# A change to a kernel

A Trainium2 kernel in Tile. Each change is traced through the code before it is run; then its result is given, and at the end why.

## The inputs

From the reference program:

~~~python
D_MODEL = 1024
BATCH = 1
SEQ = 512
DEPTH = 2
CHUNK = 64
N_A_LAYERS = DEPTH // 2
N_B_LAYERS = DEPTH - N_A_LAYERS
HEAD_DIM = 64
N_MIX_HEADS = (3 * D_MODEL // 4) // HEAD_DIM
D_MIX = N_MIX_HEADS * HEAD_DIM
N_MEM_HEADS = 4
D_MEMQ = D_MODEL - D_MIX
N_MEM = 256
LORA_W = 64
LORA_A = 64
LORA_V = 32
LORA_G = 128
LN_X_EPS = 64e-5
RMS_EPS = 1e-6
LEFT_CHUNKS = 8
BAND = (LEFT_CHUNKS + 1) * CHUNK
PAD_LEN = LEFT_CHUNKS * CHUNK
REL_CLIP = 256
REL_TABLE = CHUNK + REL_CLIP
D_FF = 256 * ((8 * D_MODEL // 3 + 255) // 256)
CONV_W = 3
kernel_name = 'hybrid_rwkv7_chunkattn_yoco_mem'
~~~

The reference program's inputs, by name, type and shape:

~~~text
x: float32 [1, 512, 1024]
mem: float32 [1, 256, 1024]
mem_norm: float32 [1024]
ln1: float32 [2, 1024]
ln2: float32 [2, 1024]
w_out: float32 [2, 1024, 1024]
w_mem_kv: float32 [2, 1024, 512]
ffn_in: float32 [2, 1024, 5632]
ffn_conv: float32 [2, 3, 2816]
ffn_conv_b: float32 [2, 2816]
ffn_out: float32 [2, 2816, 1024]
a_w_in: float32 [1, 1024, 2560]
a_mu_rkv: float32 [1, 3, 768]
a_mu_x: float32 [1, 3, 1024]
a_w0: float32 [1, 768]
a_w1: float32 [1, 1024, 64]
a_w2: float32 [1, 64, 768]
a_a0: float32 [1, 768]
a_a1: float32 [1, 1024, 64]
a_a2: float32 [1, 64, 768]
a_g1: float32 [1, 1024, 128]
a_g2: float32 [1, 128, 768]
a_k_k: float32 [1, 768]
a_k_a: float32 [1, 768]
a_r_k: float32 [1, 12, 64]
a_lnx_w: float32 [1, 768]
a_lnx_b: float32 [1, 768]
a_mu_v: float32 [0, 1024]
a_v0: float32 [0, 768]
a_v1: float32 [0, 1024, 32]
a_v2: float32 [0, 32, 768]
ln_kv: float32 [1024]
w_kv: float32 [1024, 1536]
b_w_in: float32 [1, 1024, 1024]
b_rel: float32 [1, 12, 320]
ln_f: float32 [1024]
~~~

## The kernel

This version passes the check below. Parts that the changes do not touch are left out, as marked.

~~~python
import math
from contextlib import ExitStack
import numpy as np
import concourse.bass as bass
import concourse.tile as tile
from concourse import mybir
from concourse._compat import with_exitstack
F32 = mybir.dt.float32
F32R = mybir.dt.float32r
AF = mybir.ActivationFunctionType
ALU = mybir.AluOpType
AX = mybir.AxisListType
I32 = mybir.dt.int32
PSUM = bass.MemoryType.PSUM
P = 128
S = 512
KD = 8
NPAIR = 6
NFF = 22
NMEM = 256
NCH = 8
RMS_EPS = 1e-6
LN_X_EPS = 64e-5
_VEC = [
# ... lines 25 to 33 left out
VOFF = {}
# ... lines 35 to 38 left out
NVEC = _o
_CST = [("ident", 128), ("ones_d", 2), ("blk1", 128), ("blkc", 128), ("hs1", 2), ("hsm", 2),
        ("m1", 128), ("i64", 64), ("x0", 128)]
COFF = {}
# ... lines 43 to 46 left out
NCST = _o
# ... lines 48 to 50 left out
    def put(name, a):
        o, n = COFF[name]
        c[:, o:o + n] = a
    i = np.arange(P)
    same = (i[:, None] // 64) == (i[None, :] // 64)
# ... lines 56 to 69 left out
def weave(gens, tc=None):
    live = [[g[0], float(g[1]), 0.0, 0.0, g[2] if len(g) > 2 else 0, None] for g in gens]
    now = 0.0
    while live:
        free = [e for e in live if e[5] is None or e[5]()]
        ready = [e for e in free if e[3] <= now]
        if not ready:
            now = min(e[3] for e in free)
            continue
        e = min(ready, key=lambda x: x[2] / x[1])
        e[5] = None
        try:
# ... lines 82 to 86 left out
        if callable(y):
            e[5] = y
            continue
        cost, wait = y if isinstance(y, tuple) else (y, 0)
        now += cost
        e[2] += cost
        e[3] = now + wait
@with_exitstack
def trunk_kernel(ctx, tc, A, out):
    nc = tc.nc
    PE, V, SC, GP = nc.tensor, nc.vector, nc.scalar, nc.gpsimd
    cp = ctx.enter_context(tc.tile_pool(name="cp", bufs=1))
    wp = ctx.enter_context(tc.tile_pool(name="wp", bufs=3))
    dp = ctx.enter_context(tc.tile_pool(name="dp", bufs=1, space=bass.MemoryType.DRAM))
    banks = {}
    def open_banks(stack, **n):
        for k, b in n.items():
            banks[k] = stack.enter_context(tc.tile_pool(name="ps" + k, bufs=b, space=PSUM))
    open_banks(ctx, D=2)
    cst = cp.tile([P, NCST], F32, name="cst")
    vec = cp.tile([P, NVEC], F32, name="vec")
    r1h = cp.tile([P, KD, S], F32R, name="r1h", tag="r1h")
    r1l = cp.tile([P, KD, S], F32R, name="r1l", tag="r1l")
    acc = cp.tile([P, S], F32, name="acc")
    rho = cp.tile([P, S], F32, name="rho")
    rc = cp.tile([P, 4], F32, name="rc")
    def C(name, lo=0, n=None):
        o, w = COFF[name]
        return cst[:, o + lo:o + lo + (w if n is None else n)]
    def Vc(name, i):
        return vec[:, VOFF[name][0] + i:VOFF[name][0] + i + 1]
    def ps_d(shape=(P, S)):
        return banks["D"].tile(list(shape), F32, name="psd", tag="psd")
    def ps_s(shape=(P, S)):
        return banks["S"].tile(list(shape), F32, name="pss", tag="pss")
    def ps_l(shape=(P, S)):
        return banks["L"].tile(list(shape), F32, name="psl", tag="psl")
    def ps_f():
        return banks["F"].tile([P, S], F32, name="psf", tag="psf")
    def ups():
        return ps_s((P, 8, 64))
    def open_tmp(stack, n):
        banks["tmp"] = stack.enter_context(tc.tile_pool(name="ep", bufs=n))
    def tmp(dt=F32, shape=(P, S)):
        return banks["tmp"].tile(list(shape), dt, name="tmp", tag="tmp")
    lo_on = [0]
    def split_w(raw, n, src=None):
        hi = wp.tile([P, 1024], F32R, name="whi", tag="whi")
        lo = wp.tile([P, 1024], F32R, name="wlo", tag="wlo")
        SC.copy(hi[:, :n], raw)
        if src is not None:
            SC.activation(lo[:, :n], raw, AF.Copy, scale=-1.0)
            GP.dma_start(lo[:, :n], src, accum_op=ALU.add)
        else:
            V.tensor_tensor(lo[:, :n], raw, hi[:, :n], op=ALU.subtract)
        return hi, lo
    def load_w(src, n=1024, lo=None):
        raw = wp.tile([P, 1024], F32, name="wraw", tag="wraw", bufs=2)
        nc.sync.dma_start(raw[:, :n], src)
        return split_w(raw[:, :n], n, src if (lo_on[0] if lo is None else lo) else None)
    def mm3(ps, wh, wl, ah, al, start, stop):
        PE.matmul(ps, wh, ah, start=start, stop=False)
        PE.matmul(ps, wh, al, start=False, stop=False)
        PE.matmul(ps, wl, ah, start=False, stop=stop)
    K8 = list(range(8))
    dense_at = [None]
    def behind_dense():
        return tc.issue_after(dense_at[0].ins)
    def dense(ps, units, act, order=None, start=True, stop=True):
        ks = [(w, j, k) for w, kk in units for j, k in enumerate(kk)]
        if order is not None:
            ks = [next(q for q in ks if q[2] == k) for k in order]
        for n, ((wh, wl), j, k) in enumerate(ks):
            ah, al = act(k)
            PE.matmul(ps, wh[:, j * P:(j + 1) * P], ah, start=start and n == 0, stop=False)
            dense_at[0] = PE.matmul(ps, wh[:, j * P:(j + 1) * P], al, start=False, stop=False)
            yield 432
        for n, ((wh, wl), j, k) in enumerate(ks):
            dense_at[0] = PE.matmul(ps, wl[:, j * P:(j + 1) * P], act(k)[0], start=False,
                                    stop=stop and n == len(ks) - 1)
            if n % 2 or n == len(ks) - 1:
                yield 432 if n % 2 else 216
    def run(g):
        for y in g:
            assert not callable(y) or y()
    def pair_of(h_, l_):
        return lambda k: (h_[:, k], l_[:, k])
    def split_to(h_, l_, src):
        SC.copy(h_, src)
        V.tensor_tensor(l_, src, h_, op=ALU.subtract)
    def rsqrt_small(pool, a, n):
        r = pool.tile([P, 8], F32, name="rsq", tag="rsq")
        q = pool.tile([P, 8], F32, name="rsq2", tag="rsq2")
        V.tensor_scalar(r[:, :n].bitcast(I32), a.bitcast(I32), -0.5, 1597463007.0, op0=ALU.mult, op1=ALU.add)
        for _ in range(3):
            V.tensor_tensor(q[:, :n], r[:, :n], r[:, :n], op=ALU.mult)
            V.scalar_tensor_tensor(q[:, :n], q[:, :n], -0.5, a, op0=ALU.mult, op1=ALU.mult)
            V.scalar_tensor_tensor(r[:, :n], q[:, :n], 1.5, r[:, :n], op0=ALU.add, op1=ALU.mult)
        return r
    def norm_tile(src, m, gain, h_, l_):
        sq = acc if m == 0 else tmp()
        SC.activation(sq[:], src, AF.Square)
        if m:
            V.tensor_tensor(acc[:], acc[:], sq[:], op=ALU.add)
        if gain is not None:
            scaled_split(src, m, gain, h_, l_)
    def scaled_split(src, m, gain, h_, l_):
        return (SC.activation(h_[:, m], src, AF.Copy, scale=Vc(gain, m)),
                V.scalar_tensor_tensor(l_[:, m], src, Vc(gain, m), h_[:, m], op0=ALU.mult, op1=ALU.subtract))
    norm_at = [None]
    def norm_steps(acc_, rho_, n=4, rc_=None, tied=False):
        if tied:
            yield 0, 3000
        ps = ps_s()
# ... lines 201 to 203 left out
        a = cp.tile([P, 8], F32, name="rha", tag="rha")
# ... lines 205 to 209 left out
        bc = tmp()
        norm_at[0] = V.tensor_copy(bc[:, :n * P].rearrange("p (t c) -> p t c", c=P), r[:, :n].unsqueeze(2).to_broadcast([P, n, P]))
        pt = ps_s()
        for t in range(n):
# ... lines 214 to 216 left out
    def norm_rho(*args):
        run(norm_steps(*args))
    def mem_attention(l, score, cost, dst, pr_tile, pt_tile):
        prs, pts = {}, {}
        def rows(f, hh):
            st = cp.tile([P, 16], F32, name="mst", tag="mst", bufs=2)
# ... lines 223 to 239 left out
        def turn(f, hh):
            for kt in range(2):
                ps = ps_s()
                for qt in range(4):
                    o = (qt % 2) * 256 + kt * P
                    PE.transpose(ps[:, qt * P:(qt + 1) * P], prs[f, hh, qt // 2][:, o:o + P], C("ident"))
                yield 430
                t_ = pts[f, hh, kt] = pt_tile(f, hh, kt)
                SC.copy(t_, ps[:])
        def values(f):
            pso = ps_s()
            for kt in range(2):
                for hh in range(2):
                    hs = slice(hh * 64, hh * 64 + 64)
                    PE.matmul(pso[hs, :], vm[l][:, kt, (f * 2 + hh) * 64:(f * 2 + hh + 1) * 64], pts[f, hh, kt],
                              start=kt == 0, stop=kt == 1)
            yield 1720
            dst(f, pso)
        for f in range(2):
            for hh in range(2):
                yield from rows(f, hh)
                n = f * 2 + hh
                if n > 0:
                    yield from turn((n - 1) // 2, (n - 1) % 2)
                if n == 2:
                    yield from values(0)
        yield from turn(1, 1)
        yield from values(1)
    def mem_cost(score):
        return 2 * (2 * (2 * score + 2 * 430) + 1720)
    def out_ahead(l, act, order, n, pre):
        for m in range(n):
            w = load_w(A["w_out"][l, m])
            ps = ps_d()
            pre.append((w, ps))
            yield from dense(ps[:], [(w, K8)], act, order=order, stop=False)
    def out_proj(l, act, gain, h_, l_, xT, order, pre=(), done=()):
        for m in range(KD):
            if m < len(pre):
                w, ps = pre[m]
                run(dense(ps[:], [(w, K8)], act, order=[k for k in order if k not in done], start=False))
            else:
                w = load_w(A["w_out"][l, m])
                ps = ps_f() if m in (2, 3) else ps_d()
                run(dense(ps[:], [(w, K8)], act, order=order))
            V.tensor_tensor(xT[:, m], xT[:, m], ps[:], op=ALU.add)
            norm_tile(xT[:, m], m, gain, h_, l_)
    PLAIN_RAW, BY_SEVEN = 6, (6, 7, 8, 10, 11, 12, 14, 15, 16, 18, 19)
    T1, T3, T2, T4 = range(4)
    def normed(k4, l, hp, xT, Nh, Nl, Mh, Ml):
        x2 = [tmp() for _ in range(2)]
        for u in range(2):
            k = k4 + 4 * u
            V.scalar_tensor_tensor(x2[u][:], xT[:, k], Vc(f"ln2_{l}", k), rho[:], op0=ALU.mult, op1=ALU.mult)
            split_to(Nh[:, k], Nl[:, k], x2[u][:])
        q = lambda i: x2[i // 2][:, i % 2 * 256:i % 2 * 256 + 256]
        su = hp.tile([P, 7, S], F32, name="raw", tag="raw", bufs=2)[:].rearrange("p a s -> p (a s)")[:, 0:1024]
        s_ = [su[:, i * 256:(i + 1) * 256] for i in range(4)]
        V.tensor_tensor(s_[T1], q(1), q(0), op=ALU.subtract)
        V.tensor_tensor(s_[T3], q(1), q(3), op=ALU.subtract)
        V.tensor_tensor(s_[T2], q(3), s_[T1], op=ALU.subtract)
        V.tensor_tensor(s_[T4], q(2), s_[T2], op=ALU.subtract)
        split_to(*(t[:, 2 * k4:2 * k4 + 2].rearrange("p a s -> p (a s)") for t in (Mh, Ml)), su)
    def ffn(l, hp, U, M, N, new_u, xT, after, last=None):
        (Uh, Ul), (Mh, Ml), (Nh, Nl) = U, M, N
        sp = hp.tile([P, 7, S], F32, name="sp", tag="sp")
        hid32 = {j: sp[:, j] for j in range(6)}
        def conv(g, j):
            c = tmp()
            SC.activation(c[:], g, AF.Identity, scale=Vc(f"cw2_{l}", j), bias=Vc(f"cb_{l}", j))
            conv_rest(c, g, j)
            return c
        def conv_rest(c, g, j):
            V.scalar_tensor_tensor(c[:, 1:S], g[:, 0:S - 1], Vc(f"cw1_{l}", j), c[:, 1:S], op0=ALU.mult, op1=ALU.add)
            V.scalar_tensor_tensor(c[:, 2:S], g[:, 0:S - 2], Vc(f"cw0_{l}", j), c[:, 2:S], op0=ALU.mult, op1=ALU.add)
            SC.activation(c[:], c[:], AF.Gelu)
        def plain(j, act, normed_):
            wg = load_w(A["ffn_in"][l, j, 0])
            wv = load_w(A["ffn_in"][l, j, 1])
            pg = ps_f()
            run(dense(pg[:], [(wg, K8)], act))
            pv = ps_f()
            run(dense(pv[:], [(wv, K8)], act))
            if normed_:
                c = conv(pg[:], j)
                V.tensor_tensor(hid32[j], pv[:], c[:], op=ALU.mult)
                return
            g = tmp()
            V.tensor_tensor(g[:], pg[:], rho[:], op=ALU.mult)
            c = conv(g[:], j)
            v = tmp()
            V.tensor_tensor(v[:], pv[:], rho[:], op=ALU.mult)
            V.tensor_tensor(hid32[j], v[:], c[:], op=ALU.mult)
        XN = lambda k0, h: [tuple(t[:, k0 + k, h * 256:h * 256 + 256] for t in (Nh, Nl)) for k in range(4)]
        XT = lambda i: [tuple(t[:, 2 * k + i // 2, i % 2 * 256:i % 2 * 256 + 256] for t in (Mh, Ml)) for k in range(4)]
        def prod(ps, w, x):
            (wh, wl), o = w
            for k in range(4):
                for n in range(2):
                    PE.matmul(ps, wh[:, o + k * P:o + k * P + P], x[k][n], start=k == n == 0, stop=False)
            for k in range(4):
                PE.matmul(ps, wl[:, o + k * P:o + k * P + P], x[k][0], start=False, stop=k == 3)
        def seven(j):
            raw = hp.tile([P, 7, S], F32, name="raw", tag="raw", bufs=2)
            g_, v_ = A["ffn_in"][l, j, 0], A["ffn_in"][l, j, 1]
            G1, S2, V2, G2, S3, S1, V1 = range(7)
            S4 = V1
            for o, src in ((V1, v_[:, 0:S]), (G1, g_[:, 0:S]), (V2, v_[:, S:2 * S]), (G2, g_[:, S:2 * S])):
                nc.sync.dma_start(raw[:, o], src)
            V.tensor_tensor(raw[:, S3:S1 + 1], raw[:, G1:V2 + 1:2], raw[:, V1:V1 + 1].to_broadcast([P, 2, S]), op=ALU.add)
            V.tensor_tensor(raw[:, S2], raw[:, S1], raw[:, G1], op=ALU.add)
            two = lambda o: split_w(raw[:, o:o + 2].rearrange("p a s -> p (a s)"), 1024)
            w_g1s2, w_s3s1, w_v2g2 = two(G1), two(S3), two(V2)
            V.tensor_tensor(raw[:, S4], raw[:, S2], raw[:, G2], op=ALU.add)
            w_s4 = split_w(raw[:, S4], S)
            h1, h2 = slice(0, 256), slice(256, 512)
            f1, f2, f3, f4 = (ps_f() for _ in range(4))
            g, c, v = tmp(), tmp(), tmp()
            prod(f1[:, h1], (w_g1s2, 0), XN(0, 0))
            SC.copy(g[:, h1], f1[:, h1])
            prod(f2[:, h1], (w_g1s2, S), XT(T2))
            V.tensor_tensor(g[:, h2], g[:, h1], f2[:, h1], op=ALU.subtract)
            prod(f1[:, h2], (w_s3s1, 0), XT(T3))
            V.tensor_tensor(c[:, h1], f1[:, h2], g[:, h2], op=ALU.subtract)
            prod(f3[:, h2], (w_s3s1, S), XT(T1))
            prod(f3[:, h1], (w_v2g2, 0), XT(T4))
            V.tensor_tensor(g[:, h2], g[:, h2], f3[:, h2], op=ALU.subtract)
            V.tensor_tensor(v[:].rearrange("p (a s) -> p a s", a=2), c[:, h1].unsqueeze(1).to_broadcast([P, 2, 256]),
                            f3[:].rearrange("p (a s) -> p a s", a=2), op=ALU.add)
            prod(f4[:, h1], (w_v2g2, S), XN(4, 0))
            prod(f4[:, h2], (w_s4, 0), XN(4, 1))
            V.tensor_tensor(g[:], g[:], f4[:], op=ALU.add)
            SC.activation(c[:], g[:], AF.Identity, scale=Vc(f"cw2_{l}", j), bias=Vc(f"cb_{l}", j))
            conv_rest(c, g[:], j)
            V.tensor_tensor(hid32[j], v[:], c[:], op=ALU.mult)
        hid = {}
        def halves(j, h, lo):
            hid[j] = h, lo
            split_to(h, lo, hid32[j])
        for j in range(PLAIN_RAW):
            plain(j, pair_of(Uh, Ul), False)
            if j < 4:
                normed(j, l, hp, xT, Nh, Nl, Mh, Ml)
        u32 = [new_u(i, F32) for i in range(2)]
        for j in range(6, NFF):
            hid32[j] = u32[(j - 6) // 8][:, (j - 6) % 8]
        for j in range(PLAIN_RAW, NFF):
            if j in BY_SEVEN:
                seven(j)
            else:
                plain(j, pair_of(Nh, Nl), True)
            if j == NFF - 2:
                hl = [hp.tile([P, 7, S], F32R, name="hl", tag="raw", bufs=2) for _ in range(2)]
                for k in range(8, 15):
                    halves(k, hl[0][:, k - 8], hl[1][:, k - 8])
        for k in range(8):
            halves(k, Mh[:, k], Ml[:, k])
        uh = new_u(0, F32R)
        sl = hp.tile([P, 7, S], F32R, name="sl", tag="sp")
        for k in range(15, NFF):
            halves(k, uh[:, k - 15], sl[:, k - 15])
        for m in range(KD):
            us = []
            for lo, n in ((8, 7), (0, 8), (15, 7)):
                us.append((load_w(A["ffn_out"][l, m][:, lo * P:(lo + n) * P], n * P), list(range(lo, lo + n))))
            if m == KD - 1 and last is not None:
                last(us, lambda k: hid[k])
                break
            ps = ps_d()
            run(dense(ps[:], us, lambda k: hid[k]))
            V.tensor_tensor(xT[:, m], xT[:, m], ps[:], op=ALU.add)
            after(m)
    top, bot = slice(0, 64), slice(64, 128)
    HS = (top, bot)
    actx = ExitStack()
    open_banks(actx, S=4, L=2)
    open_tmp(actx, 6)
    lp = actx.enter_context(tc.tile_pool(name="lp", bufs=1))
    kmT0 = lp.tile([P, 2, NMEM], F32, name="kmT0")
    vm0 = lp.tile([P, 2, 256], F32, name="vm0")
    vm = {0: vm0}
    kv1 = dp.tile([2, P, 2, 256], F32, name="kv1", tag="kv1")
    gsh = lp.tile([P, S], F32R, name="gsh")
    gsl = lp.tile([P, S], F32R, name="gsl")
    zw = lp.tile([P, S], F32R, name="zw")
    E = lp.tile([P, NCH, 65], F32, name="E")
    Tt3 = lp.tile([P, 3, NCH, 64], F32, name="Tt3")
    Tts = [Tt3[:, n_] for n_ in range(3)]
    om = lp.tile([P, 18], F32, name="om")
    blk1 = lp.tile([P, P], F32R, name="blk1")
    zs = lp.tile([P, S], F32R, name="zs")
    kneg = lp.tile([P, 6], F32, name="kneg")
    oka, kah = (lp.tile([P, 6], F32, name=n_) for n_ in ("oka", "kah"))
    aw0h = lp.tile([P, 12], F32, name="aw0h")
    Xs = [lp.tile([P, 8, 16], F32, name="Xs" + "ab"[n_]) for n_ in range(2)]
    kp = actx.enter_context(tc.tile_pool(name="kp", bufs=1))
    def kt_(name, shape=(P, S), bufs=None, dt=F32):
        if bufs is None:
            return kp.tile(list(shape), dt, name=name, tag=name)
        return kp.tile(list(shape), dt, name=name, tag=name, bufs=bufs)
    def flat(t, n):
        return t[:].rearrange("p a b c -> p (a b c)").rearrange("p (m s) -> p m s", m=n)
    def bc8(ap):
        return ap.unsqueeze(1).to_broadcast([P, 8, 64])
    def lora_load(idx):
        raw = wp.tile([P, 1024], F32, name="wraw", tag="wraw", bufs=2)
        nc.sync.dma_start(raw[:], A["lora"][idx])
        return raw
    nc.sync.dma_start(vec[:, 0:24], A["vec"][:, 0:24])
    xs = [Tt3[:, 0:2].rearrange("p m c t -> p m (c t)"),
          kt_("MQ", (P, 8, 128))[:].rearrange("p a b -> p (a b)").rearrange("p (m s) -> p m s", m=2)]
    xs += [flat(kt_("AR", (P, NCH, 2, 64), bufs=2), 2) for _ in range(2)]
    lraw = wp.tile([P, 1024], F32, name="wraw", tag="wraw", bufs=2)
    for m in range(KD):
        nc.sync.dma_start(xs[m // 2][:, m % 2], A["xT"][:, m])
        if m in (0, 2):
            u = slice(m * 256, m * 256 + 512)
            nc.sync.dma_start(lraw[:, u], A["lora"][0][:, u])
    nc.sync.dma_start(vec[:, 24:], A["vec"][:, 24:])
    kraw = wp.tile([P, 1024], F32, name="wraw", tag="wraw", bufs=2)
    nc.sync.dma_start(kraw[:], A["wA"][1])
    nc.sync.dma_start(cst, A["cst"])
    zeros = tmp()
    GP.memset(zeros[:, 0:256], 0.0)
    idle = ps_d()
    for _ in range(6):
        PE.matmul(idle[:, 0:256], zeros[:, 0:P], zeros[:, 0:256], start=True, stop=True)
    GP.memset(acc[:, 0:1], 0.0)
    SC.activation(acc[:, 0:1], acc[:, 0:1], AF.Tanh)
    GP.memset(E[:, :, 0:1], 1.0)
    hact = pair_of(r1h, r1l)
    mh, ml = (flat(kt_("ML", (P, 2, NCH, 192), bufs=2), 12)[:, 0:8].bitcast(F32R) for _ in range(2))
    macc = kt_("W", (P, 8, 64))[:].rearrange("p c t -> p (c t)")
    mrc = lp.tile([P, 4], F32, name="mrc")
    def lora_split(idx, raw, parts=1):
        hi, lo = zip(*((wp.tile([P, 1024], F32R, name="whi", tag="whi"), wp.tile([P, 1024], F32R, name="wlo", tag="wlo"))
                       for _ in range(2)))
        mraw = flat(kt_("KB", (P, NCH, 3, 64), bufs=2), 1)[:, 0, 0:1024]
        r3 = raw[:].rearrange("p (k f) -> p k f", k=8)
        m3 = mraw.rearrange("p (k f) -> p k f", k=8)
        n = 8 // parts
        for k in range(0, 8, n):
            s = slice(k * P, (k + n) * P)
            SC.copy(hi[0][:, s], raw[:, s])
            yield
            for nm, f0, f1 in ([("mux_w", 0, 64), ("mux_a", 64, 128)] if idx == 0 else [("mux_g", 0, 128)]):
                o = VOFF[nm][0] + k
                V.tensor_tensor(m3[:, k:k + n, f0:f1], r3[:, k:k + n, f0:f1],
                                vec[:, o:o + n].unsqueeze(2).to_broadcast([P, n, f1 - f0]), op=ALU.mult)
            SC.copy(hi[1][:, s], mraw[:, s])
            yield
        V.tensor_tensor(lo[0][:], raw[:], hi[0][:], op=ALU.subtract)
        V.tensor_tensor(lo[1][:], mraw, hi[1][:], op=ALU.subtract)
        yield list(zip(hi, lo))
    ls = lora_split(0, lraw, 2)
    for m in range(KD):
# ... lines 496 to 498 left out
    with tc.issue_after(last_x[0].ins), tc.issue_after(last_x[1].ins):
        lw = next(ls)
        kw = split_w(kraw[:], 1024)
        for m in range(KD):
            sq = acc if m == 0 else tmp()
# ... lines 504 to 518 left out
    for t_ in Tts:
        for h in range(2):
            GP.memset(t_[h * 64 + 32:h * 64 + 64, :, 0:32], 0.0)
    def lora_pair(idx, w, wm):
        pa, pb = ps_l(), ps_l()
        two = dense(pa[:], [(w, K8)], hact), dense(pb[:], [(wm, K8)], hact)
        for n in (0, 0, 1, 1) + (0, 1) * 6 + (0,) * 4 + (1,) * 4 if idx == 0 else (0,) * 12 + (1,) * 12:
            yield next(two[n])
        b_ = tmp()
        V.tensor_tensor(b_[:], pb[:], rho[:], op=ALU.mult)
        z = tmp()
        V.tensor_tensor(z[:], pa[:], rho[:], op=ALU.mult)
        V.tensor_tensor(z[:], z[:], b_[:], op=ALU.subtract)
        V.tensor_tensor(z[:, 1:S], z[:, 1:S], b_[:, 0:S - 1], op=ALU.add)
        if idx == 0:
            SC.activation(z[0:64, :], z[0:64, :], AF.Tanh)
            SC.copy(zw[0:64, :], z[0:64, :])
            SC.copy(zs[64:128, :], z[64:128, :])
            V.tensor_tensor(zw[64:128, :], z[0:64, :], zw[0:64, :], op=ALU.subtract)
            V.tensor_tensor(zs[0:64, :], z[64:128, :], zs[64:128, :], op=ALU.subtract)
        else:
            SC.activation(z[:], z[:], AF.Tanh, scale=0.5)
            V.tensor_scalar(z[:], z[:], 0.5, 0.5, op0=ALU.mult, op1=ALU.add)
            split_to(gsh[:], gsl[:], z[:])
    def mem_kv():
        for l in range(2):
# ... lines 545 to 551 left out
            for u in range(2):
                wh, wl = load_w(A["w_memv"][l, u])
                for j in range(4):
                    k = u * 4 + j
                    for t in range(2):
                        ws = slice(j * 256, (j + 1) * 256)
                        ts = slice(t * P, (t + 1) * P)
                        pt = ps[t][:, :256]
                        PE.matmul(pt, mh[:, k, ts], wh[:, ws], start=k == 0, stop=False)
                        PE.matmul(pt, ml[:, k, ts], wh[:, ws], start=False, stop=False)
                        PE.matmul(pt, mh[:, k, ts], wl[:, ws], start=False, stop=k == 7)
                    yield 650
            for t in range(2):
                SC.activation(vm_[:, t], ps[t][:, :256], AF.Copy, scale=mrc[:, t:t + 1])
            if l:
                nc.sync.dma_start(kv1[0], km)
                nc.sync.dma_start(kv1[1], vm_)
    MEMKV_COST = 2 * (16 * 648 + 8 * 650) + 600
    def c3(ap):
        return ap.rearrange("p (c t) -> p c t", c=NCH)
    I64 = COFF["i64"][0]
    def head_rsqrt(sq, sel, fix, bank, tied=False):
        ps = bank()
# ... lines 575 to 581 left out
        bc = tmp()
        V.tensor_copy(bc[:].rearrange("p (g c) -> p g c", c=64), r[:].unsqueeze(2).to_broadcast([P, 8, 64]))
        pt = bank()
        for t in range(4):
            PE.transpose(pt[:, t * P:(t + 1) * P], bc[:, t * P:(t + 1) * P], C("ident"))
        yield pt
    U = [(c, h, HS[h], HS[1 - h]) for c in range(NCH) for h in range(2)]
    MC = 16 * 80
    d2s = [dp.tile([2, 8, 2, 4, NCH, 32], F32, name="d2" + "ab"[n_], tag="d2" + "ab"[n_]) for n_ in range(2)]
    def prepare(i, T):
        weight = lambda j: load_w(A["wA"][i * 3 + j], lo=i > 1 or (i == 1 and j == 2))
        if i:
            T["w"] = weight(1)
        wa = kt_("wa", (P, 2, P))
        for h in range(2):
            nc.sync.dma_start(wa[HS[h]], A["wa2"][i].rearrange("p (a f) -> p a f", a=2))
        wah = kt_("wah", (P, 2, P), dt=F32R)
        wal = kt_("wal", (P, 2, P), dt=F32R)
# ... lines 600 to 607 left out
        sig = tmp()
        SC.activation(sig[:], pz[:], AF.Tanh, scale=0.5, bias=aw0h[:, 6 + i:7 + i])
        V.tensor_scalar(sig[:], sig[:], 0.5, 0.5, op0=ALU.mult, op1=ALU.add)
        th = kt_("a")
        SC.activation(th[:], pa[:], AF.Tanh, scale=0.5, bias=aw0h[:, i:i + 1])
        def proj(j, nm, nxt):
            w = T.pop("w")
            if nxt is not None:
                T["w"] = weight(nxt)
            ps = ps_d()
            yield from dense(ps[:], [(w, K8)], hact)
            p_ = tmp()
            V.tensor_tensor(p_[:], ps[:], rho[:], op=ALU.mult)
            d = kt_("v", bufs=2) if nm == "v" else kt_("krv", bufs=2)
            SC.activation(d[:], p_[:], AF.Copy, scale=om[:, j * 6 + i:j * 6 + i + 1])
            V.scalar_tensor_tensor(d[:, 1:S], p_[:, 0:S - 1], Vc("mu_" + nm, i), d[:, 1:S], op0=ALU.mult, op1=ALU.add)
            T[nm] = d
        dE = kt_("dE", (P, NCH), bufs=3)
        Ei = kt_("Ei")
        KB = kt_("KB", (P, NCH, 3, 64), bufs=2)
        AR = kt_("AR", (P, NCH, 2, 64), bufs=2)
# ... lines 629 to 632 left out
        def decay():
            cum = tmp()
            V.tensor_tensor_scan(cum[:], acc[:], sig[:], 0.0, op0=ALU.mult, op1=ALU.add)
            SC.activation(E[:, :, 1:65], c3(cum[:]), AF.Exp, scale=-math.exp(-0.5))
            SC.copy(dE[:], E[:, :, 64])
            SC.activation(Ei[:], cum[:], AF.Exp, scale=math.exp(-0.5))
            yield 0
        def keys():
            k = T["k"]
            SC.activation(kn[:], k[:], AF.Copy, scale=kneg[:, i:i + 1])
            sq = tmp()
            SC.activation(sq[:], kn[:], AF.Square)
            hr = head_rsqrt(sq, "hs1", lambda o, p: V.tensor_scalar(o, p, 1e-24, None, op0=ALU.max), ps_s, i < NPAIR - 1)
            yield next(hr)
            pr_ = next(hr)
# ... lines 648 to 652 left out
            f = tmp()
            SC.activation(f[:], th[:], AF.Identity, scale=kah[:, i:i + 1], bias=oka[:, i:i + 1])
            V.tensor_tensor(kh[:], k[:], f[:], op=ALU.mult)
            T["keys"] = V.tensor_tensor(KB[:, :, 0, :], c3(kh[:]), c3(Ei[:]), op=ALU.mult)
# ... lines 657 to 661 left out
            d1 = dp.tile([2, 4, NCH, 16, 16], F32, name="d1", tag="d1", bufs=2)
            for u in range(4):
                rw = slice(u * 32, u * 32 + 32)
                SC.copy(Lc[rw], psl[rw, :, u % 2 * 32:u % 2 * 32 + 32])
                for b_ in range(2):
                    o = u * 32 + b_ * 16
                    nc.sync.dma_start(d1[b_, u].rearrange("c i s -> i c s"), Lc[o:o + 16, :, b_ * 16:b_ * 16 + 16])
            T["scores"] = pe, SC.copy(KB[:, :, 2, :], KB[:, :, 0, :])
            Lr = kt_("Lr", (P, 16, 16))
            for g in range(2):
                for b_ in range(2):
                    o = g * 64 + b_ * 32
                    nc.sync.dma_start(Lr[o:o + 32], d1[b_].rearrange("u c i s -> (u c) i s"))
            X, X0 = Xs[i % 2], C("x0").rearrange("p (m i) -> p m i", i=16)
            for q in range(15):
                k, n = q // 2 + 1, 15 - q
                L1 = Lr[:, q + 1:, q:q + 1]
                if q == 0:
                    u = kt_("Xu", (P, 120))
                    uv = u[:].rearrange("p (m i) -> p m i", i=15)
                    V.tensor_tensor(uv, L1.rearrange("p i o -> p o i").to_broadcast([P, 8, 15]),
                                    X0[:, :, 0:1].to_broadcast([P, 8, 15]), op=ALU.mult)
                    V.tensor_tensor(X[:, :, 1:], X0[:, :, 1:], uv, op=ALU.add)
                    continue
# ... lines 686 to 691 left out
                uv = u[:, 0:k * n].rearrange("p (m i) -> p m i", i=n)
                V.tensor_tensor(uv, L1.rearrange("p i o -> p o i").to_broadcast([P, k, n]),
                                X[:, 0:k, q:q + 1].to_broadcast([P, k, n]), op=ALU.mult)
                V.tensor_tensor(X[:, 0:k, q + 1:], X[:, 0:k, q + 1:], uv, op=ALU.add)
            d2 = d2s[i % 2]
            for g in range(2):
                for b_ in range(2):
                    o = g * 64 + b_ * 32
                    nc.sync.dma_start(d2[b_, :, g, :, :, b_ * 16:b_ * 16 + 16].rearrange("m u c i -> (u c) m i"),
                                      X[o:o + 32])
            Tc = kt_("Tc", (P, NCH, 32))
            for u in range(4):
                T["sent"] = nc.sync.dma_start(Tc[u * 32:u * 32 + 32], d2[:, :, :, u].rearrange("b m g c i -> (b m g) c i"))
            T.update(Lc=Lc, Tc=Tc)
            yield MC
# ... lines 707 to 721 left out
        at = {1: decay(), n0: kk, n0 + 3: kk, n0 + 6: kk, n0 + 8: bo}
# ... lines 723 to 732 left out
    PREP_COST = 24 * 648 + 860 + 700 + 430 + MC + 430
    def front(i, T, nxt=None):
        v, KB, AR, Tt, Lc, Tc = c3(T["v"][:]), T["KB"], T["AR"], T["Tt"], T["Lc"], T["Tc"]
        ML = kt_("ML", (P, 2, NCH, 192), bufs=2)
        for c4 in range(2):
# ... lines 738 to 743 left out
            for h in range(2):
                V.tensor_tensor(ML[:, h, c4 * 4:c4 * 4 + 4, 0:128], ps[h][:],
                                C("m1").unsqueeze(1).to_broadcast([P, 4, 128]), op=ALU.mult)
            yield 1000
        Rq = kt_("Rq", (P, 8, 64), bufs=2)
        SC.copy(Rq[:], AR[:, :, 1, :])
        VT = kt_("VT", (P, 3, NCH, 64), bufs=2)
        def rows_kb():
            ps = [ups(), ups()]
            for c in range(8):
                for h in range(2):
                    PE.transpose(ps[h][:, c], KB[HS[h], c, 1 - h:3 - h].rearrange("p s t -> p (s t)"),
                                 cst[HS[h], I64:I64 + 64])
            for h in range(2):
                SC.copy(ML[:, h, :, 128:192], ps[h][:])
        def rows_av():
            ps = [ups(), ups()]
            for c in range(8):
                for h in range(2):
                    PE.matmul(ps[h][HS[h], c], AR[HS[h], c, 0], cst[HS[h], I64:I64 + 64], start=True, stop=True)
                for h in range(2):
                    PE.matmul(ps[h][HS[1 - h], c], v[HS[h], c], C("blkc", h * 64, 64)[HS[h]], start=True, stop=True)
            for h in range(2):
                SC.copy(VT[:, h], ps[h][:])
# ... lines 768 to 771 left out
        if nxt is not None:
            yield lambda: "scores" in nxt
        else:
            yield 0, 9000
        def tied():
            order = ExitStack()
            for ins in (dense_at[0],) if nxt is None else (nxt["keys"], *nxt["scores"]):
                order.enter_context(tc.issue_after(ins.ins))
            return order
# ... lines 781 to 785 left out
        ps = ps_s((P, 8, 16))
# ... lines 787 to 795 left out
        Y = kt_("Y", (P, NCH, 16))
        with tied():
            SC.copy(Y[:], ps[:])
            for u in range(4):
                rw = slice(u * 32, u * 32 + 32)
                tt = SC.copy(Tt[rw, :, u % 2 * 32:u % 2 * 32 + 32], Tc[rw])
                if nxt is None and u == 0:
                    tc.keep_in_program_order(tt)
        yield 200, 600
        ps = ps_s((P, 8, 16))
# ... lines 806 to 816 left out
    FRONT_COST = 2 * 1000 + 1000 + 3 * 800
    def own_tiles():
        return (kt_("W", (P, 8, 64)), kt_("MQ", (P, 8, 128)), kt_("X", (P, 8, 32)), kt_("Tl", (P, NCH, 32)),
                kt_("g2h", (P, P), dt=F32R), kt_("g2l", (P, P), dt=F32R), ps_l)
    def other_tiles():
        ar = kt_("AR", (P, NCH, 2, 64), bufs=2)[:].rearrange("p c s t -> p (c s t)")
        part = lambda o, n: ar[:, o:o + 8 * n].rearrange("p (c t) -> p c t", c=8)
        mq = kt_("KB", (P, NCH, 3, 64), bufs=2)[:].rearrange("p c s t -> p (c s t)")[:, 0:1024]
        mq = mq.rearrange("p (c t) -> p c t", c=8)
        g = kt_("Lr", (P, 2, P), dt=F32R)
        return part(0, 64), mq, part(512, 32), part(768, 32), g[:, 0], g[:, 1], ps_d
    def back(i, T, dst, tiles=own_tiles, go=None):
        Rq, dE, bon, ML, VT, Tt = (T[n] for n in ("Rq", "dE", "bon", "ML", "VT", "Tt"))
        W, MQ, X5, Tl, g2h, g2l, bank = tiles()
        for lo in (slice(0, 32), slice(64, 96)):
            V.transpose(Tl[lo], Tt[lo, :, 0:32])
        ps = ups()
        for c, h, ap, vp in U:
            lo, hi_ = slice(h * 64, h * 64 + 32), slice(h * 64 + 32, h * 64 + 64)
            PE.matmul(ps[hi_, c, 0:32], ML[lo, h, c, 32:64], Tl[lo, c], start=True, stop=True,
                      tile_position=(h * 64, h * 64 + 32))
        for h in range(2):
# ... lines 839 to 841 left out
        ps = ups()
# ... lines 843 to 846 left out
        ps = ups()
        for c, h, ap, vp in U:
            lo, hi_ = slice(h * 64, h * 64 + 32), slice(h * 64 + 32, h * 64 + 64)
            PE.matmul(ps[lo, c, 0:32], X5[hi_, c], Tt[hi_, c, 32:64], start=True, stop=True,
                      tile_position=(h * 64 + 32, h * 64))
        for h in range(2):
            lo = slice(h * 64, h * 64 + 32)
            SC.copy(Tt[lo, :, 32:64], ps[lo, :, 0:32])
        yield 650, 400
        for c4 in (slice(0, 4), slice(4, 8)):
# ... lines 857 to 866 left out
        for c4 in (slice(0, 4), slice(4, 8)):
            ps = ps_s((P, 4, 128))
            for c in range(c4.start, c4.stop):
                for h in range(2):
                    PE.matmul(ps[HS[h], c % 4], W[HS[h], c], ML[HS[h], h, c, 64:192], start=True, stop=True)
            V.tensor_tensor(MQ[:, c4, 64:128], ps[:, :, 64:128], C("i64").unsqueeze(1).to_broadcast([P, 4, 64]), op=ALU.add)
            V.tensor_tensor(MQ[:, c4, 0:64], ps[:, :, 0:64], Rq[:, c4], op=ALU.add)
            yield 1100
        g2 = tmp(F32, (P, P))
        nc.sync.dma_start(g2, A["g2"][i])
        psg = ups()
        for c, h, ap, vp in U:
            PE.matmul(psg[ap, c], ML[:, h, c, 128:192], VT[:, h, c], start=True, stop=True)
        V.tensor_tensor(G, psg[:], dE[:].unsqueeze(2).to_broadcast([P, NCH, 64]), op=ALU.mult)
        SC.copy(St[:, 1], G[:, 0])
        yield MC
# ... lines 883 to 903 left out
        tc.keep_in_program_order(SC.copy(g2h[:], g2[:]))
        V.tensor_tensor(g2l[:], g2[:], g2h[:], op=ALU.subtract)
        yield 0, 1700
        hr = head_rsqrt(sq, "hsm", lambda o, p: V.tensor_scalar(o, p, LN_X_EPS, None, op0=ALU.add), ps_s)
        yield next(hr)
        pr_ = next(hr)
# ... lines 910 to 913 left out
        V.tensor_tensor(yc[:], yc[:], pr_[:], op=ALU.mult)
        SC.activation(yc[:], yc[:], AF.Identity, scale=Vc("lnx_w", i), bias=Vc("lnx_b", i))
        V.tensor_tensor(yc[:], yc[:], bon[:], op=ALU.add)
        dst(i, yc, pg)
        yield 1080
    BACK_COST = 2 * 650 + 2 * MC + 4 * 1100 + 1700 + 6 * 150 + 7 * 150 + 700 + 1080
    mixd = dp.tile([4, P, S], F32, name="mixd", tag="mixd")
    def dst_mix(i, yc, pg):
        V.tensor_tensor(yc[:], yc[:], pg[:], op=ALU.mult)
        if i < 4:
            nc.sync.dma_start(mixd[i], yc[:])
        else:
            split_to(r1h[:, i], r1l[:, i], yc[:])
    def q_mem(src, act, qm):
        for f in range(2):
            w = load_w(src(f))
            ps = ps_d()
            yield from dense(ps[:], [(w, K8)], act)
            V.scalar_tensor_tensor(qm[f], ps[:], 0.125, rho[:], op0=ALU.mult, op1=ALU.mult)
    def dst_mem(f, pso):
        SC.copy(r1h[:, 6 + f], pso[:])
        V.tensor_tensor(r1l[:, 6 + f], pso[:], r1h[:, 6 + f], op=ALU.subtract)
    def flush_mix():
        for m in range(4):
            t_ = tmp()
            with tc.issue_after(Ts[NPAIR - 1]["sent"].ins):
                nc.sync.dma_start(t_[:], mixd[m])
            split_to(r1h[:, m], r1l[:, m], t_[:])
            yield 1
    def chain(*gs_):
        for g in gs_:
            yield from g
    def lora_one():
        with tc.issue_after(norm_at[0].ins):
            *_, lw_ = lora_split(1, lora_load(1))
        yield from lora_pair(1, *lw_)
    lora0 = lora_pair(0, *lw)
    for _ in range(20):
# ... lines 952 to 954 left out
    norm_rho(acc, rho[:])
    GP.memset(acc[:], 1.0)
    GP.memset(acc[:, 0:S:64], 0.0)
    run(lora0)
    first = prepare(0, Ts[0])
    for _ in range(5):
        next(first)
    memT = [flat(kt_("AR", (P, NCH, 2, 64), bufs=2), 4) for _ in range(2)]
    for u in range(2):
        nc.sync.dma_start(memT[u], A["memT"][:, 4 * u:4 * u + 4])
    with tc.issue_after(norm_at[0].ins):
        for m in range(KD):
# ... lines 967 to 970 left out
        for m in range(KD):
            src = memT[m // 4][:, m % 4]
            SC.activation(mh[:, m], src, AF.Copy, scale=Vc("mem_norm", m))
            V.scalar_tensor_tensor(ml[:, m], src, Vc("mem_norm", m), mh[:, m], op0=ALU.mult, op1=ALU.subtract)
    zero = tmp()
    GP.memset(zero[:, 0:256], 0.0)
    for d_ in d2s:
        nc.sync.dma_start(d_[:].rearrange("b m g u c i -> (b m g u) (c i)"), zero[:, 0:256])
# ... lines 979 to 991 left out
    def score_a(ps, f, hh, qc):
        PE.matmul(ps, qmA[f][HS[hh], qc], kmT0[HS[hh], f], start=True, stop=True)
# ... lines 994 to 996 left out
    def later(ns):
        yield 0, ns
    def told(g, n):
        yield from g
        over.add(n)
    def ahead():
        yield lambda: "mem" in over and "state" in Ts[NPAIR - 1]
        yield from out_ahead(0, act1, AHEAD, 2, pre)
    AHEAD = [0, 1, 2, 3, 4, 6, 7]
# ... lines 1006 to 1014 left out
    mid = ctx.enter_context(tc.tile_pool(name="mid", bufs=1))
    xT = mid.tile([P, KD, S], F32, name="xT")
    r2h = mid.tile([P, KD, S], F32R, name="r2h")
    r2l = mid.tile([P, KD, S], F32R, name="r2l")
# ... lines 1019 to 1022 left out
    open_banks(fctx, S=2, F=4)
    open_tmp(fctx, 6)
    hp = fctx.enter_context(tc.tile_pool(name="hpA", bufs=1))
    def new_h(i, dt):
        return hp.tile([P, KD, S], dt, name="u" + "hl"[i], tag="u" + "hl"[i])
# ... lines 1028 to 1034 left out
    with ExitStack() as bctx:
        open_banks(bctx, S=6)
        open_tmp(bctx, 4)
        bp = bctx.enter_context(tc.tile_pool(name="bp", bufs=1))
        ap_ = bctx.enter_context(tc.tile_pool(name="ap", bufs=2))
        mixb = dp.tile([KD, P, S], F32, name="mixb", tag="mixb")
        kmT1, vm1 = (bp.tile([P, 2, 256], F32, name=n_) for n_ in ("kmT1", "vm1"))
        vm[1] = vm1
        nc.sync.dma_start(kmT1, kv1[0])
        nc.sync.dma_start(vm1, kv1[1])
        def put_aside(m, src):
            t_ = tmp()
            SC.copy(t_[:], src)
            nc.sync.dma_start(mixb[m], t_[:])
        def take_back(*ms):
            for m in ms:
                yield lambda: (m if m < 4 else f"m{m - 6}") in done
                t_ = tmp()
                nc.sync.dma_start(t_[:], mixb[m])
                split_to(r2h[:, m], r2l[:, m], t_[:])
                yield 1
# ... lines 1056 to 1058 left out
        LAG = 3
        UNITS = [0, 1, "m0", "m1", 2, 3, 4, 5]
        def after_unit(i, n):
            at = UNITS.index(i) - n
            return lambda: at < 0 or UNITS[at] in done
        def q_proj(i, T, unit=None):
            yield after_unit(i if unit is None else unit, 3)
            w = load_w(A["wB"][i])
            ps = ps_d()
            yield from dense(ps[:], [(w, K8)], act2)
            q = tmp()
            V.scalar_tensor_tensor(q[:], ps[:], 0.125, rho[:], op0=ALU.mult, op1=ALU.mult)
            qs = ap_.tile([P, 2, S], F32R, name="qs", tag="qs", bufs=3)
            for h in range(2):
                SC.copy(qs[HS[h], h], q[HS[h]])
                V.tensor_tensor(qs[HS[1 - h], h], q[HS[h]], qs[HS[h], h], op=ALU.subtract)
            T["q"] = qs
        def k_proj(i, T):
# ... lines 1077 to 1082 left out
            ks = ap_.tile([P, 2, S], F32R, name="ks", tag="ks")
            kl = ap_.tile([P, 2, S], F32R, name="kl", tag="kl")
# ... lines 1085 to 1091 left out
        def v_proj(g):
            yield lambda: g < 2 or 2 * g - 3 in done
            vS[g] = ap_.tile([P, 4, 256], F32, name="vS", tag="vS")
# ... lines 1095 to 1108 left out
        def attention(i, T):
            yield lambda: "k" in T and i // 2 in vS
            qs, (ks, kl) = T["q"], T["k"]
            big = [ap_.tile([P, S], F32, name="big", tag="big", bufs=3) for hh in range(2)]
# ... lines 1113 to 1115 left out
            pts = [ap_.tile([P, 4, S], F32, name="ptT", tag="ptT", bufs=3) for hh in range(2)]
            sbs = {}
            def rows(hh, qt):
                n = (qt + 1) * P
                st = ap_.tile([P, 4], F32, name="st", tag="st", bufs=6)
# ... lines 1121 to 1125 left out
                sb = sbs[hh, qt] = ap_.tile([P, S], F32, name="sb", tag="sb", bufs=4)
# ... lines 1127 to 1131 left out
            def turn(hh, qt):
                n = (qt + 1) * P
                pst_ = ps_s()
                for kt in range(qt + 1):
                    PE.transpose(pst_[:, kt * P:(kt + 1) * P], sbs[hh, qt][:, kt * P:(kt + 1) * P], C("ident"))
                yield n * 0.85
                SC.copy(pts[hh][:, 0:qt + 1, qt * P:(qt + 1) * P], pst_[:, :n].rearrange("p (a b) -> p a b", b=P))
# ... lines 1139 to 1157 left out
        ATT_COST = 2 * 1280 * 1.7 + 2300
# ... lines 1159 to 1162 left out
        def pt_tile(f, hh, kt):
            if f not in ptB:
                ptB[f] = ap_.tile([P, 4, S], F32, name="ptT", tag="ptT", bufs=3)
            return ptB[f][:, hh * 2 + kt]
        Tm = [{}, {}]
        def mem_qk(f):
            yield from q_proj(6 + f, Tm[f], f"m{f}")
            yield after_unit(f"m{f}", 2)
            ks = ap_.tile([P, 2, S], F32R, name="ks", tag="ks")
            kl = ap_.tile([P, 2, S], F32R, name="kl", tag="kl")
            for h in range(2):
                SC.copy(ks[HS[h], h, :NMEM], kmT1[HS[h], f])
                SC.copy(ks[HS[1 - h], h, :NMEM], kmT1[HS[h], f])
                for rows_ in HS:
                    V.tensor_tensor(kl[rows_, h, :NMEM], kmT1[HS[h], f], ks[HS[h], h, :NMEM], op=ALU.subtract)
            Tm[f]["k"] = ks, kl
        def score_b(ps, f, hh, qc):
            ks, kl = Tm[f]["k"]
            PE.matmul(ps, Tm[f]["q"][:, hh, qc], ks[:, hh, :NMEM], start=True, stop=False)
            PE.matmul(ps, Tm[f]["q"][:, hh, qc], kl[:, hh, :NMEM], start=False, stop=True)
        def dst_memb(f, pso):
            put_aside(6 + f, pso[:])
            done.add(f"m{f}")
        def wait_for(c):
            yield c
        memB = mem_attention(1, score_b, 430, dst_memb,
                             lambda hh, q2: ap_.tile([P, S], F32, name="sb", tag="sb", bufs=4), pt_tile)
        pre = []
        att = [attention(i, Tb[i]) for i in range(NPAIR)]
        weave([(chain(*att[:2], wait_for(lambda: "k" in Tm[1]), memB, *att[2:]), NPAIR * ATT_COST + mem_cost(430)),
               (chain(*qk(1), mem_qk(0), mem_qk(1), v_proj(1), *qk(2), *qk(3), v_proj(2), q_proj(4, Tb[4]),
                      q_proj(5, Tb[5]), take_back(0, 1), k_proj(4, Tb[4]), take_back(2, 6, 7), k_proj(5, Tb[5]),
# ... lines 1195 to 1197 left out
    with ExitStack() as fctx:
        open_banks(fctx, S=2, F=4)
        open_tmp(fctx, 6)
        hp = fctx.enter_context(tc.tile_pool(name="hpB", bufs=1))
        out_proj(1, act2, "ln2_1", r1h, r1l, xT, [0, 1, 2, 6, 7, 3, 4, 5], pre, [0, 1, 2, 6, 7, 3])
        norm_rho(acc, rho[:])
        def after(m):
            norm_tile(xT[:, m], m, None, None, None)
            SC.activation(xT[:, m], xT[:, m], AF.Copy, scale=Vc("ln_f", m))
        def finish(us, hid):
            m = KD - 1
            hts = (slice(0, 256), slice(256, 512))
            def half(u):
                ps = pss[u] = ps_d((P, 256))
                yield from dense(ps[:], us, lambda k: tuple(t[:, hts[u]] for t in hid(k)))
            def store(u):
# ... lines 1214 to 1223 left out
                for g in range(0, KD, 4):
                    o = wp.tile([P, 1024], F32, name="wraw", tag="wraw", bufs=2)
# ... lines 1226 to 1233 left out
        def new_r1(i, dt):
            return cp.tile([P, KD, S], dt, name=("r1h", "r1l")[i], tag=("r1h", "r1l")[i])
        nh_, nl_ = (hp.tile([P, KD, S], F32R, name=n_, tag=n_) for n_ in ("nh", "nl"))
        ffn(1, hp, (r1h, r1l), (r2h, r2l), (nh_, nl_), new_r1, xT, after, finish)
def _wtile(w, nf=P):
    nk = w.shape[0] // P
    nm = w.shape[1] // nf
    return np.ascontiguousarray(w.reshape(nk, P, nm, nf).transpose(2, 1, 0, 3).reshape(nm, P, nk * nf))
def _vtile(w):
    n = w.shape[1] // 256
    return np.ascontiguousarray(w.reshape(2, 4, P, n, 256).transpose(3, 0, 2, 1, 4).reshape(n, 2, P, 1024))
def _cols(v):
    return v.reshape(-1, P).T
def layout(i):
    g = {k: np.asarray(v) for k, v in i.items()}
    A = {}
# ... lines 1250 to 1267 left out
    lo = np.concatenate([g["a_w1"][0], g["a_a1"][0], g["a_g1"][0]], axis=1)
    A["lora"] = _wtile(lo)
    pair = lambda w: np.ascontiguousarray(w.reshape(-1, 6, P).transpose(1, 0, 2))
# ... lines 1271 to 1277 left out
        t = _wtile(g["ffn_in"][l])
# ... lines 1279 to 1287 left out
def kernel(**inputs):
# ... lines 1289 to 1292 left out
    A = layout(inputs)
    nc = _bacc.Bacc("TRN2", target_bir_lowering=False, num_devices=1)
    arrays, aps = {}, {}
    for name, a in A.items():
        arrays[f"in_{name}_dram"] = a
        aps[name] = nc.dram_tensor(f"in_{name}_dram", a.shape, _mybir.dt.from_np(a.dtype), kind="ExternalInput").ap()
    out = nc.dram_tensor("out_0_dram", (P, KD, S), F32, kind="ExternalOutput").ap()
# ... lines 1300 to 1305 left out
~~~

## The check

Each version is built for the chip and then run in the instruction-level simulator with its race detector on. The run must end, and the outputs must be finite and agree with the reference within bounds. A version can fail by a data race, a semaphore race, a deadlock, NaN or inf, wrong values, a read of memory that it has not written, or a refusal by the build. The simulator fills memory that was never written with NaN and refuses most reads of bytes that still belong to an earlier tile. Tile gives a tile its slot at its first write; tiles of one tag take their slots in the order in which the code first writes them, while other ready work may be reordered; a deadlock over slots is found when the kernel is built.

## Change 1, to the kernel above

~~~diff
--- before.py
+++ after.py
@@ -284,7 +284,7 @@
                 run(dense(ps[:], [(w, K8)], act, order=order))
             V.tensor_tensor(xT[:, m], xT[:, m], ps[:], op=ALU.add)
             norm_tile(xT[:, m], m, gain, h_, l_)
-    PLAIN_RAW, BY_SEVEN = 6, (6, 7, 8, 10, 11, 12, 14, 15, 16, 18, 19)
+    PLAIN_RAW, BY_SEVEN = 6, tuple(range(6, 22))
     T1, T3, T2, T4 = range(4)
     def normed(k4, l, hp, xT, Nh, Nl, Mh, Ml):
         x2 = [tmp() for _ in range(2)]
@@ -342,14 +342,22 @@
         def seven(j):
             raw = hp.tile([P, 7, S], F32, name="raw", tag="raw", bufs=2)
             g_, v_ = A["ffn_in"][l, j, 0], A["ffn_in"][l, j, 1]
-            G1, S2, V2, G2, S3, S1, V1 = range(7)
+            second = A["ffn_in"][l, j].rearrange("a p s -> p a s")[:, :, S:2 * S]
+            G1, S2, G2, V2, S3, S1, V1 = range(7)
             S4 = V1
-            for o, src in ((V1, v_[:, 0:S]), (G1, g_[:, 0:S]), (V2, v_[:, S:2 * S]), (G2, g_[:, S:2 * S])):
+            nc.sync.dma_start(raw[:, G2:V2 + 1], second)
+            for o, src in ((V1, v_[:, 0:S]), (G1, g_[:, 0:S])):
                 nc.sync.dma_start(raw[:, o], src)
-            V.tensor_tensor(raw[:, S3:S1 + 1], raw[:, G1:V2 + 1:2], raw[:, V1:V1 + 1].to_broadcast([P, 2, S]), op=ALU.add)
+            pair = lambda o: raw[:, o:o + 2].rearrange("p a s -> p (a s)")
+            hi = wp.tile([P, 1024], F32R, name="whi", tag="whi")
+            lo = wp.tile([P, 1024], F32R, name="wlv", tag="wraw", bufs=2)
+            SC.copy(hi[:], pair(G2))
+            SC.activation(lo[:], pair(G2), AF.Copy, scale=-1.0)
+            GP.dma_start(lo[:].rearrange("p (a s) -> p a s", a=2), second, accum_op=ALU.add)
+            w_g2v2 = hi, lo
+            V.tensor_tensor(raw[:, S3:S1 + 1], raw[:, G1:V2 + 1:3], raw[:, V1:V1 + 1].to_broadcast([P, 2, S]), op=ALU.add)
             V.tensor_tensor(raw[:, S2], raw[:, S1], raw[:, G1], op=ALU.add)
-            two = lambda o: split_w(raw[:, o:o + 2].rearrange("p a s -> p (a s)"), 1024)
-            w_g1s2, w_s3s1, w_v2g2 = two(G1), two(S3), two(V2)
+            w_g1s2, w_s3s1 = split_w(pair(G1), 1024), split_w(pair(S3), 1024)
             V.tensor_tensor(raw[:, S4], raw[:, S2], raw[:, G2], op=ALU.add)
             w_s4 = split_w(raw[:, S4], S)
             h1, h2 = slice(0, 256), slice(256, 512)
@@ -362,11 +370,11 @@
             prod(f1[:, h2], (w_s3s1, 0), XT(T3))
             V.tensor_tensor(c[:, h1], f1[:, h2], g[:, h2], op=ALU.subtract)
             prod(f3[:, h2], (w_s3s1, S), XT(T1))
-            prod(f3[:, h1], (w_v2g2, 0), XT(T4))
+            prod(f3[:, h1], (w_g2v2, S), XT(T4))
             V.tensor_tensor(g[:, h2], g[:, h2], f3[:, h2], op=ALU.subtract)
             V.tensor_tensor(v[:].rearrange("p (a s) -> p a s", a=2), c[:, h1].unsqueeze(1).to_broadcast([P, 2, 256]),
                             f3[:].rearrange("p (a s) -> p a s", a=2), op=ALU.add)
-            prod(f4[:, h1], (w_v2g2, S), XN(4, 0))
+            prod(f4[:, h1], (w_g2v2, 0), XN(4, 0))
             prod(f4[:, h2], (w_s4, 0), XN(4, 1))
             V.tensor_tensor(g[:], g[:], f4[:], op=ALU.add)
             SC.activation(c[:], g[:], AF.Identity, scale=Vc(f"cw2_{l}", j), bias=Vc(f"cb_{l}", j))
@@ -388,7 +396,7 @@
                 seven(j)
             else:
                 plain(j, pair_of(Nh, Nl), True)
-            if j == NFF - 2:
+            if j == NFF - 1:
                 hl = [hp.tile([P, 7, S], F32R, name="hl", tag="raw", bufs=2) for _ in range(2)]
                 for k in range(8, 15):
                     halves(k, hl[0][:, k - 8], hl[1][:, k - 8])
~~~

### Trace

1. The diff, hunk by hunk.
 - `BY_SEVEN` becomes `tuple(range(6, 22))`: every j from 6 to 21 runs `seven`, in both layers.
 - In `seven`, indices 2 and 3 of `raw` swap names (G2=2, V2=3). One DMA loads both from `second`. A new pair `hi` (tag "whi") and `lo` (pool `wp`, tag "wraw", bufs 2) is built with an accumulating DMA. The S3/S1 add uses step 3. `split_w` calls drop from four to three.
 - The two `prod` calls on the old `w_v2g2` take `w_g2v2` with offsets S and 0.
 - The `hl` tiles move from after j=20 to after j=21 (pool `hp`, tag "raw").

2. `BY_SEVEN`. The newcomers are 9, 13, 17, 20, 21. `hid32[j]` for j>=6 is `u32[(j - 6) // 8][:, (j - 6) % 8]`: j=6 gives u32[0][0], j=13 gives [0][7], j=14 gives [1][0], j=21 gives [1][7]. All are in range and do not depend on the method. `Vc(f"cw2_{l}", j)` was already used up to 21 by `plain`. `seven` reads Nh/Nl and Mh/Ml; `normed` fills these for k4 = 0..3, covering k = 0..7 and Mh columns 0..7, before j=6.

3. Does `second` load what its names say? `A["ffn_in"][l, j]` has remaining dims (a, p, s), since `[l, j, 0]` is a [P, 1024] source. `rearrange("a p s -> p a s")[:, :, S:2 * S]` is [128, 2, 512] with a=0 the gate and a=1 the value. `raw[:, G2:V2 + 1]` is columns 2 and 3: 2 receives g_[:, 512:1024], 3 receives v_[:, 512:1024]. These are the old G2 and V2 sources. V1 (6) and G1 (0) are loaded individually. Columns 1, 4 and 5 are computed, so nothing in the seven columns is read unwritten.

4. Are the sums the same? `raw[:, G1:V2 + 1:3]` is 0:4:3, columns 0 and 3, G1 and V2. Before it was 0:3:2, columns 0 and 2, again G1 and V2. The output 4:6 gets S3 = G1+V1 and S1 = V2+V1. S2 (1) = S1+G1; S4 (6) = S2+G2, overwriting V1 after its last reader, a WAR that Tile tracks. Shapes are [P,2,512] on all three operands, all in SBUF from partition 0, so the VectorE quadrant question does not arise. `pair(G1)` is G1,S2 and `pair(S3)` is S3,S1, as before.

5. Do the products pick the right half? `w_g2v2` holds G2 at 0..511 and V2 at 512..1023. `prod(f3[:, h1], (w_g2v2, S), XT(T4))` reads V2; before, offset 0 of `w_v2g2` was V2. `prod(f4[:, h1], (w_g2v2, 0), XN(4, 0))` reads G2; before, S gave G2. Largest slice: o + 3*128 + 128 = 1024, within the tile. The algebra is unchanged.

6. Is the new low half right? `SC.copy(hi[:], pair(G2))` rounds to F32R; `SC.activation(lo[:], pair(G2), AF.Copy, scale=-1.0)` writes minus the same rounded value; the DMA adds the source: lo = w - hi. This is `split_w` with `src`, which `prepare` already reaches through `lo=i > 1 or ...`. Element order: `lo` viewed "p (a s) -> p a s" with a=2 against `second` puts gate at 0..511 and value at 512..1023, matching `pair(G2)`.

7. Is that DMA legal and ordered? It is issued by GpSimd; the Trainium skill on DMA ties accumulate and cast to SWDGE, and here an F32 source goes into an F32R tile. Its destination is SBUF with partitions outermost. It reads its destination, so the warning there is that nothing holds the bytes against another access; the accesses of `lo` are the ACT write before it and the PE reads after it, both dependencies on one tile for which Tile emits the waits. Each element is named once. Per partition it has two 2 KiB runs, 256 runs per side, no explosion of descriptors.

8. Does "wraw" deadlock? Its tiles are 4096 bytes, like `lo`, so no space is added. Before j=6 its users are `load_w` in `plain`; their raws die once the split reads them. From j=6 only `wlv` uses it, one per trip: seven(6) and seven(7) take two slots, seven(8) needs the one freed by f4's first product in seven(6). No later tile feeds that product. After j=21 `ffn_out` loads wait for those slots in order. No cycle.

9. Does "whi" deadlock? Order per trip: g2v2, g1s2, s3s1, s4, with three slots. The fourth, s4, must wait for some earlier one. If it takes the g1s2 slot, that frees after f1's first and f2's product. If it had to take the g2v2 slot, it would wait for f4's h1 product, which on PE follows f1's h2 product; that one shares a bank with f1's h1 half, read by `SC.copy(g[:, h1], f1[:, h1])`. Could that copy sit behind `SC.copy(hi)` of s4 on ACT? It comes later in code.

10. Testing it: the g copy depends on f1's h1 product (g1s2, already split) and a `tmp` slot, not on s4. While s4's write lacks a slot it is not ready, and ready work of another tag may be placed ahead. PE products before f4's h2 half need nothing from s4, and the DVE split of s4 gates only that half. So the graph has no cycle: g1s2 → f1 → g copy → f1 h2 → f3 → f4 h1 → slot → s4 → f4 h2. "wlo" has three users per trip on three slots, freed by the previous trip in order.

11. F banks and tmp: f1..f4 take the four F slots each trip; consecutive `seven` calls already occurred (6,7,8). g, c, v take three of six tmp slots. No change.

12. Does `hl` at j=21 still precede its uses? It takes the two "raw" slots after seven(20) and seven(21), whose raws end at their splits. If it had stayed at 20, seven(21)'s raw would follow `hl`, whose life lasts through `ffn_out`, which needs hid 21: a cycle. The move avoids this. `halves(8..14)` reads u32[0][2..7] and u32[1][0], all written. `halves(0..7)` overwrites Mh/Ml after seven(21)'s XT reads, a tracked WAR. `new_u(0, F32R)` follows the last reads of u32[0] (k up to 13); k=15..21 reads u32[1].

13. Accuracy: five more of 22 column blocks per layer use the seven-product scheme with the same split terms. Rounding grows slightly; the bounds are not printed, but no new kind of term appears.

14. Weighing: indices, halves and slots agree. The riskiest new access is the accumulating DMA into the `wraw`-tagged `lo`, closed by the matching layouts and the single ACT writer before it. The remaining risk is the four-on-three "whi" order, closed by step 10. The forecast is a pass.

Verdict before the run: it passes the check (chance of passing: 85 in 100).

### Result

The version passed the check.

## Why change 1 passed

A near version deadlocked:

~~~text
DeadlockException: Deadlock detected!
Tile uh_7768 (needed by I-7770, InstTensorCopy from kernel.py::175) is waiting for a slot of tag 'uh' (without tag= or offset=, a tile's tag is its name) of pool 'hpA' (bufs=1); all of that tag's slots are held by uh_5734.
Tile raw_7627 (needed by I-7628, InstDMACopy from kernel.py::348) is waiting for a slot of tag 'raw' (without tag= or offset=, a tile's tag is its name) of pool 'hpA' (bufs=2); all of that tag's slots are held by hl_7611, hl_7612.
If the tiles on a line above must be live at the same time, raise bufs= for their tag or give some of them another tag.
  line 1309, in kernel: with _tile.TileContext(nc) as tc:
~~~

From that version to this one (the hunks that bear on the fault; 2 others are left out):

~~~diff
--- before.py
+++ after.py
@@ -398,5 +397,5 @@
             else:
                 plain(j, pair_of(Nh, Nl), True)
-            if j == NFF - 2:
+            if j == NFF - 1:
                 hl = [hp.tile([P, 7, S], F32R, name="hl", tag="raw", bufs=2) for _ in range(2)]
                 for k in range(8, 15):
~~~

The most fragile place is the exit from the `seven` loop. With `BY_SEVEN` covering 6 to 21, j=21 also takes a `raw` tile, from a tag with `bufs=2`. The two `hl` tiles use the same tag and stay live as hidden operands until `ffn_out`. `if j == NFF - 1:` writes them only after `seven(21)` has taken its slot, and both older raws can end at their splits.

The near version had `if j == NFF - 2:`. Its message shows the result: `raw_7627`, needed by a DMA copy, waits while `hl_7611` and `hl_7612` hold both slots. They cannot be released before `ffn_out`, whose sums need hidden block 21, which `seven(21)` must produce. The message's `uh` line likely follows from it: `halves(k, Mh[:, k], Ml[:, k])` must wait for the XT reads of `seven(21)`, so hidden blocks 6 and 7, held in `u32[0]`, stay unread and `uh_5734` keeps the slot that `uh_7768` wants.

The kernel before the change could use `NFF - 2` because 20 and 21 were `plain`, which takes no `raw`. The rule, slots held until the last reader, comes from the message and the code. The other differing lines are not printed, and they were not run: that build gave no program.

On a chip. No chip run of this version is shown, and a pass in the simulator leaves that open.

The trace in hindsight. The forecast was right. Step 12 decided it: it named the `hl` slots, `seven(21)`'s raw and `ffn_out`'s need for hidden block 21, and foresaw the cycle that the near version's message shows. It did not mention the knock-on wait for `uh`. The recounts agree: newcomers 9, 13, 17, 20, 21; `split_w` calls four to three; columns 0 and 3 for step 3; 256 runs of 2 KiB; three `wlo` and four `whi` tiles per trip. The pass settles steps 9 and 10 on the four `whi` tiles over three slots, and step 13, which rested on bounds not printed. Step 7's ordering is settled for the simulator only.

To carry over. When a loop's last trips switch to a path that takes a tile of a shared tag, check that long-lived tiles that can hold all of that tag's slots are first written after the last such trip, if their release depends on that trip's result.
